# A change to a kernel

A Trainium2 kernel in Tile. Each change is traced through the code before it is run; then its result is given, and at the end why.

## The reference

~~~python
import math
import jax, jax.numpy as jnp
from jax import lax
import numpy as np
D_MODEL = 1024
BATCH = 1
SEQ = 1024
DEPTH = 1
BRANCH_WIDTH = D_MODEL
N_BRANCHES = 3
CHUNK = 128
GMLP_GROUPS = 8
GMLP_GROUP_DIM = BRANCH_WIDTH // GMLP_GROUPS
CONV_WIDTH = 31
XATTN_HEADS = 4
XATTN_HEAD_DIM = BRANCH_WIDTH // XATTN_HEADS
MEM_LEN = 256
OFF_A_U = 0
OFF_A_V = OFF_A_U + BRANCH_WIDTH
OFF_A_G = OFF_A_V + BRANCH_WIDTH
OFF_B_A = OFF_A_G + BRANCH_WIDTH
OFF_B_B = OFF_B_A + BRANCH_WIDTH
OFF_B_G = OFF_B_B + BRANCH_WIDTH
OFF_C_Q = OFF_B_G + BRANCH_WIDTH
OFF_C_G = OFF_C_Q + BRANCH_WIDTH
OFF_MERGE = OFF_C_G + BRANCH_WIDTH
N_IN = OFF_MERGE + N_BRANCHES * D_MODEL
RMS_EPS = 1e-6
LN_EPS = 1e-5
kernel_name = "hybrid_gmlp_conformer_xattn_gated_merge"
def rms_norm(x, g):
    xf = x.astype(jnp.float32)
    y = xf * lax.rsqrt(jnp.mean(xf * xf, axis=-1, keepdims=True) + RMS_EPS)
    return (y * g.astype(jnp.float32)).astype(x.dtype)
def layer_norm(x, g, b):
    xf = x.astype(jnp.float32)
    mu = jnp.mean(xf, axis=-1, keepdims=True)
    xc = xf - mu
    var = jnp.mean(xc * xc, axis=-1, keepdims=True)
    y = xc * lax.rsqrt(var + LN_EPS)
    return (y * g.astype(jnp.float32) + b.astype(jnp.float32)).astype(x.dtype)
def gmlp_spatial_gate(u, v, w_s, b_s):
    bsz, seq, width = v.shape
    n_chunks = seq // CHUNK
    mask = jnp.tril(jnp.ones((CHUNK, CHUNK), dtype=bool))
    ws = jnp.where(mask[None], w_s, 0.0).astype(v.dtype)
    vr = v.reshape(bsz, n_chunks, CHUNK, GMLP_GROUPS, GMLP_GROUP_DIM)
    sv = jnp.einsum('gts,bcsgd->bctgd', ws, vr) + b_s.T.astype(v.dtype)[None, None, :, :, None]
    return u * sv.reshape(bsz, seq, width)
def causal_depthwise_conv(x, w, b):
    k = w.astype(x.dtype)[:, None, :]
    y = lax.conv_general_dilated(
        x, k, window_strides=(1,), padding=[(CONV_WIDTH - 1, 0)],
        dimension_numbers=('NWC', 'WIO', 'NWC'), feature_group_count=x.shape[-1])
    return y + b.astype(x.dtype)
def memory_cross_attention(q, mem_n, w_kv):
    bsz, seq, _ = q.shape
    kv = jnp.einsum('bmd,de->bme', mem_n, w_kv).reshape(bsz, MEM_LEN, 2, XATTN_HEADS, XATTN_HEAD_DIM)
    k, v = kv[:, :, 0], kv[:, :, 1]
    qh = q.reshape(bsz, seq, XATTN_HEADS, XATTN_HEAD_DIM)
    scores = jnp.einsum('bshd,bmhd->bhsm', qh.astype(jnp.float32), k.astype(jnp.float32))
    probs = jax.nn.softmax(scores * (1.0 / math.sqrt(XATTN_HEAD_DIM)), axis=-1).astype(v.dtype)
    out = jnp.einsum('bhsm,bmhd->bshd', probs, v)
    return out.reshape(bsz, seq, BRANCH_WIDTH)
def setup_inputs(seed: int = 0) -> dict:
    key = jax.random.key(seed)
    ks = jax.random.split(key, 20)
    f32 = jnp.float32
    nrm = lambda k, shape, scale: jax.random.normal(k, shape, f32) * scale
    return {
        "x": nrm(ks[0], (BATCH, SEQ, D_MODEL), 1.0),
        "mem": nrm(ks[1], (BATCH, MEM_LEN, D_MODEL), 1.0),
        "norm_g": 1.0 + nrm(ks[2], (DEPTH, D_MODEL), 0.02),
        "mem_norm_g": 1.0 + nrm(ks[3], (DEPTH, D_MODEL), 0.02),
        "w_in": nrm(ks[4], (DEPTH, D_MODEL, N_IN), D_MODEL ** -0.5),
        "gmlp_ln_g": 1.0 + nrm(ks[5], (DEPTH, BRANCH_WIDTH), 0.02),
        "gmlp_ln_b": nrm(ks[6], (DEPTH, BRANCH_WIDTH), 0.02),
        "w_s": nrm(ks[7], (DEPTH, GMLP_GROUPS, CHUNK, CHUNK), CHUNK ** -0.5),
        "b_s": 1.0 + nrm(ks[8], (DEPTH, GMLP_GROUPS, CHUNK), 0.02),
        "conv_w": nrm(ks[9], (DEPTH, CONV_WIDTH, BRANCH_WIDTH), CONV_WIDTH ** -0.5),
        "conv_b": nrm(ks[10], (DEPTH, BRANCH_WIDTH), 0.02),
        "conv_ln_g": 1.0 + nrm(ks[11], (DEPTH, BRANCH_WIDTH), 0.02),
        "conv_ln_b": nrm(ks[12], (DEPTH, BRANCH_WIDTH), 0.02),
        "w_kv": nrm(ks[13], (DEPTH, D_MODEL, 2 * BRANCH_WIDTH), D_MODEL ** -0.5),
        "w_branch": nrm(ks[14], (DEPTH, N_BRANCHES, BRANCH_WIDTH, D_MODEL), BRANCH_WIDTH ** -0.5),
        "w_out": nrm(ks[15], (DEPTH, D_MODEL, D_MODEL), D_MODEL ** -0.5),
        "final_norm_g": 1.0 + nrm(ks[16], (D_MODEL,), 0.02),
    }
def reference(x, mem, norm_g, mem_norm_g, w_in, gmlp_ln_g, gmlp_ln_b, w_s, b_s,
              conv_w, conv_b, conv_ln_g, conv_ln_b, w_kv, w_branch, w_out, final_norm_g):
    W = BRANCH_WIDTH
    for l in range(DEPTH):
        h = rms_norm(x, norm_g[l])
        z = jnp.einsum('bsd,de->bse', h, w_in[l])
        u = jax.nn.gelu(z[..., OFF_A_U:OFF_A_U + W])
        v = layer_norm(jax.nn.gelu(z[..., OFF_A_V:OFF_A_V + W]), gmlp_ln_g[l], gmlp_ln_b[l])
        br_a = gmlp_spatial_gate(u, v, w_s[l], b_s[l]) * jax.nn.silu(z[..., OFF_A_G:OFF_A_G + W])
        glu = z[..., OFF_B_A:OFF_B_A + W] * jax.nn.sigmoid(z[..., OFF_B_B:OFF_B_B + W])
        c = causal_depthwise_conv(glu, conv_w[l], conv_b[l])
        c = jax.nn.silu(layer_norm(c, conv_ln_g[l], conv_ln_b[l]))
        br_b = c * jax.nn.silu(z[..., OFF_B_G:OFF_B_G + W])
        mem_n = rms_norm(mem, mem_norm_g[l])
        att = memory_cross_attention(z[..., OFF_C_Q:OFF_C_Q + W], mem_n, w_kv[l])
        br_c = att * jax.nn.silu(z[..., OFF_C_G:OFF_C_G + W])
        branches = jnp.stack([br_a, br_b, br_c], axis=2)
        proj = jnp.einsum('bsnw,nwd->bsnd', branches, w_branch[l])
        gates = jax.nn.sigmoid(z[..., OFF_MERGE:OFF_MERGE + N_BRANCHES * D_MODEL]).reshape(
            x.shape[0], x.shape[1], N_BRANCHES, D_MODEL)
        merged = jnp.einsum('bsnd,bsnd->bsd', gates, proj)
        x = x + jnp.einsum('bsd,de->bse', merged, w_out[l])
    return rms_norm(x, final_norm_g)
_first_inputs = setup_inputs
def setup_inputs(seed=0):
    import zlib
    import numpy as np
    out = dict(_first_inputs(seed))
    spreads = {}
    factors = {'norm_g': 5.557,
     'mem_norm_g': 8.0,
     'gmlp_ln_g': 8.0,
     'gmlp_ln_b': 8.0,
     'b_s': 8.0,
     'conv_b': 8.0,
     'conv_ln_g': 8.0,
     'conv_ln_b': 8.0,
     'final_norm_g': 2.86}
    for name, (base, spread) in spreads.items():
        noise = np.random.default_rng([zlib.crc32(name.encode()), seed]).standard_normal(out[name].shape)
        drawn = base * np.exp(spread * noise) if base else spread * noise
        out[name] = __import__('jax').numpy.asarray(drawn.astype(out[name].dtype))
    for name, factor in factors.items():
        out[name] = (out[name] * factor).astype(out[name].dtype)
    return out
_narrow_inputs = setup_inputs
def setup_inputs(seed=0):
    out = dict(_narrow_inputs(seed))
    wider = {'gmlp_ln_g': 5.64,
     'gmlp_ln_b': 5.6,
     'b_s': 4.4,
     'conv_b': 9.62,
     'conv_ln_g': 12.0,
     'conv_ln_b': 12.0,
     'final_norm_g': 3.23}
    for name, times in wider.items():
        mean = out[name].mean()
        out[name] = (mean + times * (out[name] - mean)).astype(out[name].dtype)
    return out
_drawn_inputs = setup_inputs
def setup_inputs(seed=0):
    import zlib
    import numpy as np
    out = dict(_drawn_inputs(seed))
    spreads = {}
    factors = {}
    for name, (base, spread) in spreads.items():
        noise = np.random.default_rng([zlib.crc32(name.encode()), seed]).standard_normal(out[name].shape)
        drawn = base * np.exp(spread * noise) if base else spread * noise
        out[name] = __import__('jax').numpy.asarray(drawn.astype(out[name].dtype))
    for name, factor in factors.items():
        out[name] = (out[name] * factor).astype(out[name].dtype)
    return out
~~~

## The kernel

This version passes the check below. Parts that the changes do not touch are left out, as marked.

~~~python
from contextlib import ExitStack
import concourse.bass as bass
import concourse.tile as tile
from concourse import mybir
from concourse.masks import make_identity
from concourse._compat import with_exitstack
F32 = mybir.dt.float32
F32R = mybir.dt.float32r
AF = mybir.ActivationFunctionType
ALU = mybir.AluOpType
AX = mybir.AxisListType
PSUM = bass.MemoryType.PSUM
DRAM = bass.MemoryType.DRAM
P = 128
D = 1024
S = 1024
KT = D // P
TT = S // P
H = 512
M = 256
MT = M // P
HEADS = 4
HD = 256
TAPS = 31
PAD = TAPS - 1
RMS_EPS = 1e-6
LN_EPS = 1e-5
BLK_U, BLK_V, BLK_GA, BLK_BA, BLK_BB, BLK_GB, BLK_Q, BLK_GC, BLK_M0 = range(9)
(COL_NORM, COL_MEMN, COL_CLG, COL_CLB, COL_CB, COL_LNG, COL_LNB) = range(0, 56, 8)
COL_CW = 56
NCOL = COL_CW + KT * TAPS
@with_exitstack
def trunk(ctx, tc, xt, x, memt, wf, wv, wkf, wkv, wbr, wb1, wo, wst, bs, cols, fng, out):
    nc = tc.nc
    V, A, G, T = nc.vector, nc.scalar, nc.gpsimd, nc.tensor
    const = ctx.enter_context(tc.tile_pool(name="const", bufs=1))
    wpool = ctx.enter_context(tc.tile_pool(name="wpool", bufs=2))
    slots = ctx.enter_context(tc.tile_pool(name="slots", bufs=NSLOT))
    small = ctx.enter_context(tc.tile_pool(name="small", bufs=2))
    dram = ctx.enter_context(tc.tile_pool(name="dram", bufs=1, space=DRAM))
    ps1 = ExitStack()
    bank1 = ps1.enter_context(tc.tile_pool(name="bank1", bufs=8, space=PSUM))
    uid = [0]
    def nm(s):
        uid[0] += 1
        return f"{s}_{uid[0]}"
    def slot(dt=F32, shape=(P, 1024), s="s"):
        return slots.tile(list(shape), dt, tag="slot", name=nm(s))
    def op(shape=(P, 2, H), s="op"):
        return wpool.tile(list(shape), F32R, tag="op", name=nm(s), bufs=NOP)
    def half(s="u"):
        return wpool.tile([P, H], F32, tag="half", name=nm(s), bufs=NHALF)
    def bank(s="b"):
        return bank1.tile([P, H], F32, tag="b", name=nm(s))
    def f(ap):
        return ap.bitcast(F32)
    def split(src, hi, lo):
        A.copy(hi, src)
        V.tensor_tensor(lo, src, f(hi), ALU.subtract)
    def keep(ins):
        tc.keep_in_program_order(ins)
    def raw_load(src, pin=False):
        raw = wpool.tile([P, 1024], F32, tag="raw", name=nm("raw"), bufs=NRAW)
        ins = nc.sync.dma_start(out=raw, in_=src)
        if pin:
            keep(ins)
        return raw
    def wchunk(src, raw=None):
        hi, lo = op((P, 1024), "whi"), op((P, 1024), "wlo")
        split(raw_load(src) if raw is None else raw, hi, lo)
        return hi, lo
    def flat(ps):
        return ps.rearrange("p a b -> p (a b)")
    def rsqrt(a, w):
        s = small.tile([P, w], F32, tag=f"rs_s{w}", name=nm("rs_s"))
        y = small.tile([P, w], F32, tag=f"rs_y{w}", name=nm("rs_y"))
        t = small.tile([P, w], F32, tag=f"rs_t{w}", name=nm("rs_t"))
        A.activation(out=s, in_=a, func=AF.Sqrt)
        V.reciprocal(out=y, in_=s)
        V.tensor_tensor(t, y, y, ALU.mult)
        V.tensor_tensor(t, t, a, ALU.mult)
        V.tensor_scalar(t, t, -0.5, 1.5, ALU.mult, ALU.add)
        V.tensor_tensor(y, y, t, ALU.mult)
        return y
    def mean_rsqrt(ssum, n, eps, ps):
        for i in range(n):
            T.matmul(ps[:, i:i + 1], ssum[:, i * P:(i + 1) * P], ones[:, 0:1], start=True, stop=True)
        a = small.tile([P, n], F32, tag=f"ms{n}", name=nm("ms"))
        V.tensor_scalar(a, ps[:, :n], 1.0 / D, eps, ALU.mult, ALU.add)
        return rsqrt(a, n)
    def spread(r, n, dst, mk):
        for i0 in range(0, n, 4):
            w = min(4, n - i0)
            ps = mk()
            for i in range(w):
                dg = small.tile([P, P], F32, tag="dg", name=nm("dg"), bufs=4)
                V.tensor_scalar(dg, ident, r[:, i0 + i:i0 + i + 1], None, ALU.mult)
                T.matmul(ps[:, i * P:(i + 1) * P], ones, dg, start=True, stop=True)
            A.copy(dst[:, i0 * P:(i0 + w) * P], ps[:, :w * P])
    def sumsq(src, acc_tile, first, w):
        if first:
            A.activation(out=acc_tile, in_=src, func=AF.Square)
        else:
            sq = slot(shape=(P, w), s="sq")
            A.activation(out=sq, in_=src, func=AF.Square)
            V.tensor_tensor(acc_tile, acc_tile, sq, ALU.add)
    def store(dst, src):
        G.dma_start(out=dst, in_=src)
    def load(src, dt=F32, shape=(P, 1024), s="ld", eng=None):
        t = slot(dt, shape, s)
        (eng or (nc.sync if dt == F32 else G)).dma_start(out=t, in_=src)
        return t
    def spill(s, dt=F32, shape=(P, S)):
        return dram.tile(list(shape), dt, name=nm(s))
    ones = const.tile([P, P], F32, name="ones")
    G.memset(ones, 1.0)
    onesd = const.tile([P, P], F32, name="onesd")
    G.memset(onesd, 1.0 / D)
    ident = const.tile([P, P], F32, name="ident")
    make_identity(nc, ident)
    col = const.tile([P, NCOL], F32, name="col")
    A.dma_start(out=col, in_=cols)
    def c1(base, k):
        return col[:, base + k:base + k + 1]
    ahead = []
    def kv_ahead(n):
        i = len(ahead)
        while i < min(n, 2 * KT):
            t = slot(s="kvraw")
            keep(nc.sync.dma_start(out=t, in_=wkf[i] if i < KT else wkv[i - KT]))
            ahead.append(t)
            i += 1
    ahead.append(slot(s="kvraw"))
    mraw = [slot(shape=(P, 4, M), s="mraw") for _ in range(2)]
    keep(nc.sync.dma_start(out=ahead[0][:, :H], in_=wkf[0][:, :H]))
    keep(nc.sync.dma_start(out=mraw[0][:, :2, :], in_=memt[0][:, :2, :]))
    keep(nc.sync.dma_start(out=mraw[0][:, 2:, :], in_=memt[0][:, 2:, :]))
    keep(nc.sync.dma_start(out=ahead[0][:, H:], in_=wkf[0][:, H:]))
    keep(nc.sync.dma_start(out=mraw[1], in_=memt[1]))
    kv_ahead(2)
    xr = [None] * KT
    def x_load(k):
        xr[k] = slot(s="xr")
        keep(nc.sync.dma_start(out=xr[k], in_=xt[k]))
# ... lines 145 to 149 left out
        src = mraw[k // 4][:, k % 4, :]
        A.activation(out=mhi[k], in_=src, func=AF.Copy, scale=c1(COL_MEMN, k))
        V.scalar_tensor_tensor(out=mlo[k], in0=src, scalar=c1(COL_MEMN, k), in1=f(mhi[k]),
                               op0=ALU.mult, op1=ALU.subtract)
    mrb = const.tile([P, M], F32, name="mrb")
# ... lines 155 to 159 left out
    def k_out(e, ps):
        hd, e2 = divmod(e, 2)
        if e2 == 0:
            kks[hd] = slot(F32R, (P, 2, 2, M), "k")
        kk = kks[hd]
        tmp = half("kt")
        V.tensor_tensor(tmp[:, :M], ps[:, :M], mrb, ALU.mult)
        split(tmp[:, :M], kk[:, 0, e2, :], kk[:, 1, e2, :])
        if e2 == 1:
            store(kdram[hd], f(kks.pop(hd)))
    late = []
    xg = [None] * KT
    def x_gain(k):
        v = xr[k][:, :H]
        xg[k] = slot(F32R, (P, 2, H), "xg")
        A.activation(out=xg[k][:, 0, :], in_=v, func=AF.Copy, scale=c1(COL_NORM, k))
        V.scalar_tensor_tensor(out=xg[k][:, 1, :], in0=v, scalar=c1(COL_NORM, k), in1=f(xg[k][:, 0, :]),
                               op0=ALU.mult, op1=ALU.subtract)
# ... lines 178 to 186 left out
        ps = bank()
# ... lines 188 to 205 left out
    B = [[[None] * 4 for _ in range(2)] for _ in range(2)]
    def x_norm(k, c):
        v = xr[k][:, c * H:(c + 1) * H]
        V.scalar_tensor_tensor(out=v, in0=v, scalar=c1(COL_NORM, k), in1=rb[:, c * H:(c + 1) * H],
                               op0=ALU.mult, op1=ALU.mult)
        q = slot(F32R, (P, 2, H), "B")
        split(v, q[:, 0, :], q[:, 1, :])
        B[k // 4][c][k % 4] = q
    nsq = 0
    def squares(n):
        nonlocal nsq
        for k in range(nsq, min(nsq + n, KT)):
            sumsq(xr[k], xsum, k == 0, S)
            nsq = k + 1
# ... lines 220 to 247 left out
    def combine(k):
        b11, b12 = xr[k][:, :H], xr[k][:, H:]
        b21, b22 = xr[k + 4][:, :H], xr[k + 4][:, H:]
        t1, t2 = half("t1"), half("t2")
        for lst, o, x0, x1 in ((T1, t1, b12, b11), (T2, t2, b22, t1), (T3, b12, b22, b12), (T4, b21, b21, t2)):
            V.tensor_tensor(o, x0, x1, ALU.subtract)
            q = slot(F32R, (P, 2, H), "T")
            split(o, q[:, 0, :], q[:, 1, :])
            lst.append(q)
    nx = 0
    vadram = spill("vad", shape=(TT, P, D))
    for th in range(2):
        va = [slot(s="va") for _ in range(4)]
        for ch in range(2):
            pst = [bank() for _ in range(4)]
            for c in range(4):
                hi, lo = wchunk(None, raw_load(wv[ch * 4 + c], True))
                for t in range(4):
                    ts_ = slice(t * P, (t + 1) * P)
                    for kk2 in range(2):
                        k = 2 * c + kk2
                        q = B[k // 4][1][k % 4] if th else xg[k]
                        ws = slice(kk2 * H, (kk2 + 1) * H)
                        for j, (a, w) in enumerate(((0, hi), (1, hi), (0, lo))):
                            T.matmul(pst[t], q[:, a, ts_], w[:, ws], start=(k == 0 and j == 0),
                                     stop=(k == KT - 1 and j == 2))
# ... lines 274 to 292 left out
        mv = small.tile([P, 4, 2], F32, tag="mv", name=nm("mv"))
        for t in range(4):
            st = small.tile([P, 2, 6], F32, tag="st", name=nm("st"))
# ... lines 296 to 298 left out
        va_a = small.tile([P, 4], F32, tag="vaa", name=nm("va_a"))
        V.tensor_scalar(va_a, mv[:, :, 1], LN_EPS, None, ALU.add)
        vr = rsqrt(va_a, 4)
        vm = small.tile([P, 4], F32, tag="vam", name=nm("va_m"))
        V.scalar_tensor_tensor(out=vm, in0=mv[:, :, 0], scalar=-1.0, in1=vr, op0=ALU.mult, op1=ALU.mult)
        for t in range(4):
            A.activation(out=va[t], in_=va[t], func=AF.Identity, scale=vr[:, t:t + 1], bias=vm[:, t:t + 1])
            store(vadram[th * 4 + t], va[t])
    pend = []
    def prod(ps, w, m, start, stop):
        for k in range(4):
            ks = slice(k * P, (k + 1) * P)
            for j, (a, b) in enumerate(((0, 0), (0, 1), (1, 0))):
                T.matmul(ps, w[:, a, ks], m[k][:, b, :], start=(start and k == 0 and j == 0),
                         stop=(stop and k == 3 and j == 2), skip_group_check=not start)
    def operand(src):
        o = op()
        split(src, o[:, 0, :], o[:, 1, :])
        return o
    def pair(blk, p, consume):
        r0, r1 = raw_load(wf[blk, 2 * p]), raw_load(wf[blk, 2 * p + 1])
        a11, a12, a21, a22 = r0[:, :H], r0[:, H:], r1[:, :H], r1[:, H:]
        s1, s2, s3, s4 = [wpool.tile([P, H], F32, tag="sum", name=nm("sum"), bufs=NSUM) for _ in range(4)]
        V.tensor_tensor(s1, a21, a22, ALU.add)
        V.tensor_tensor(s2, s1, a11, ALU.subtract)
        o11 = operand(a11)
        x, z = bank("x"), bank("z")
        prod(x, o11, B[0][0], True, True)
        p1 = half("p1")
        A.copy(p1, x)
        if pend:
            pend.pop(0)()
        o12 = operand(a12)
        V.tensor_tensor(s3, a11, a21, ALU.subtract)
        V.tensor_tensor(s4, a12, s2, ALU.subtract)
        prod(z, o12, B[1][0], True, True)
        ca, cb = slot(s="ca"), slot(s="cb")
        V.tensor_tensor(ca[:, :H], z, p1, ALU.add)
        if pend:
            pend.pop(0)()
        os2 = operand(s2)
        prod(x, os2, T2, False, True)
        u2 = half("u2")
        A.copy(u2, x)
        os1 = operand(s1)
        y = bank("y")
        prod(y, os1, T1, True, True)
        os3 = operand(s3)
        prod(x, os3, T3, False, True)
        u3 = half("u3")
        A.copy(u3, x)
        V.tensor_tensor(cb[:, H:], y, u3, ALU.add)
        o22 = operand(a22)
        os4 = operand(s4)
        def fin1():
            prod(x, o22, T4, False, True)
        def fin2():
            prod(y, os4, B[1][1], False, True)
            V.tensor_tensor(ca[:, H:], y, u2, ALU.add)
            consume(ca, cb, x)
        pend.extend((fin1, fin2))
    def apply(func):
        def go(ca, cb, x):
            A.activation(out=ca, in_=ca, func=func)
            A.activation(out=cb[:, :H], in_=x, func=func)
            A.activation(out=cb[:, H:], in_=cb[:, H:], func=func)
        return go
    def finish(ca, cb, x):
        A.copy(cb[:, :H], x)
    def kept(fn, then):
        def go(ca, cb, x):
            fn(ca, cb, x)
            then(ca, cb)
        return go
    todo = []
    def pump(n):
        while n and todo:
            try:
                next(todo[0])
                n -= 1
            except StopIteration:
                todo.pop(0)
    cdram = [spill("cd") for _ in range(KT)]
    csum = slot(s="csum")
    def conv(e, g):
        cw = COL_CW + e * TAPS
        a = slot(s="conv") if e else csum
        V.tensor_scalar(a, g, col[:, cw + PAD:cw + PAD + 1], c1(COL_CB, e), ALU.mult, ALU.add)
        yield
        for j in range(PAD):
            n = S - PAD + j
            V.scalar_tensor_tensor(out=a[:, PAD - j:], in0=g[:, :n], scalar=col[:, cw + j:cw + j + 1],
                                   in1=a[:, PAD - j:], op0=ALU.mult, op1=ALU.add)
            yield
        store(cdram[e], a)
        if e:
            V.tensor_tensor(csum, csum, a, ALU.add)
            yield
    def to_dram(dst):
        def go(p):
            def then(ca, cb):
                store(dst[2 * p], ca)
                store(dst[2 * p + 1], cb)
            return then
        return go
    def spills(s):
        return [spill(s) for _ in range(KT)]
# ... lines 406 to 408 left out
    def hold(key):
        def then(ca, cb):
            held[key] = (ca, cb)
        return then
    def glu(p):
        def then(ca, cb):
            for i, (c, sg) in enumerate(zip((ca, cb), held.pop("b"))):
                V.tensor_tensor(c, c, sg, ALU.mult)
                todo.append(conv(2 * p + i, c))
        return then
    gate = {}
    def spatial_load(p):
        ws = small.tile([P, 2, P], F32, tag="ws", name=nm("ws"))
        bsb = small.tile([P, 2, P], F32, tag="bsb", name=nm("bsb"))
        keep(nc.sync.dma_start(out=ws, in_=wst[:, 2 * p:2 * p + 2, :]))
        keep(nc.sync.dma_start(out=bsb.rearrange("p g t -> p (g t)"),
                               in_=bs[:, 2 * p * P:(2 * p + 2) * P].broadcast_to([P, 2 * P])))
        G.affine_select(out=ws, in_=ws, pattern=[[0, 2], [1, P]], compare_op=ALU.is_ge, fill=0.0, base=0,
                        channel_multiplier=-1)
        gate[p] = (ws, bsb)
    def spatial_bias(p):
        ws, bsb = gate[p]
        ps = bank("ws")[:, :2 * P]
        T.matmul(ps, ones, ws.rearrange("p g t -> p (g t)"), start=True, stop=True)
        for i in range(2):
            V.scalar_tensor_tensor(out=bsb[:, i, :], in0=ps[:, i * P:(i + 1) * P], scalar=c1(COL_LNB, 2 * p + i),
                                   in1=bsb[:, i, :], op0=ALU.mult, op1=ALU.add)
    def hold_u(p):
        def then(ca, cb):
            held["u"] = (ca, cb)
            spatial_bias(p)
        return then
    vas = {}
    def va_load(g):
        va = slot(shape=(P, TT, P), s="va")
        nc.sync.dma_start(out=va, in_=vadram[:, :, g * P:(g + 1) * P].rearrange("t p d -> p t d"))
        return va
    def ugate(p):
        def then(ca, cb):
            ws, bsb = gate.pop(p)
            for i, (c, u) in enumerate(zip((ca, cb), held.pop("u"))):
                V.tensor_tensor(c, c, u, ALU.mult)
                g = 2 * p + i
                va = vas.pop(g, None) or va_load(g)
                for hf in range(2):
                    ps = bank("sp")
                    for t in range(4):
                        T.matmul(ps[:, t * P:(t + 1) * P], va[:, 4 * hf + t, :], ws[:, i, :], start=True, stop=True)
                    ps4 = ps.rearrange("p (a b) -> p a b", b=P)
                    V.scalar_tensor_tensor(out=ps4, in0=ps4, scalar=c1(COL_LNG, g),
                                           in1=bsb[:, i:i + 1, :].broadcast_to([P, 4, P]),
                                           op0=ALU.mult, op1=ALU.add)
                    hs = slice(hf * H, (hf + 1) * H)
                    V.tensor_tensor(c[:, hs], c[:, hs], ps, ALU.mult)
            to_dram(udram)(p)(ca, cb)
        return then
    W11, W12, W21, W22 = range(4)
    SUMS = {"1": (W11,), "2": (W12,), "6": (W11, W21, W22), "5": (W21, W22), "7": (W11, W21), "4": (W22,),
            "3": (W11, W12, W21, W22)}
    sdram = {(i, j): [dram.tile([P, 2 * H], F32, name=nm("sw")) for _ in range(2)] for i in SUMS for j in range(2)}
    def wsum(i, j):
        t = slot(F32R, s="ws")
        for n, b in enumerate(SUMS[i]):
            src = wb1[2 * b + j]
            if n:
                G.dma_start(out=f(t), in_=src, accum_op=ALU.add)
            else:
                nc.sync.dma_start(out=f(t), in_=src)
            yield
        hi = slot(F32R, s="wsh")
        split(f(t), hi, t)
        yield
        store(sdram[i, j][0], f(hi))
        store(sdram[i, j][1], f(t))
        yield
    sums = [wsum(i, j) for i in SUMS for j in range(2)]
    def spump(n):
        while n and sums:
            try:
                next(sums[0])
                n -= 1
            except StopIteration:
                sums.pop(0)
    bra = {}
    sig, silu, gelu = apply(AF.Sigmoid), apply(AF.Silu), apply(AF.Gelu_apprx_tanh)
    for p in range(4):
        for i, (blk, fn, then) in enumerate((
            (BLK_BB, sig, hold("b")),
            (BLK_BA, finish, glu(p)),
            (BLK_U, gelu, hold_u(p)),
            (BLK_GA, silu, ugate(p)),
            (BLK_GC, silu, to_dram(sgcdram)(p)),
            (BLK_GB, silu, to_dram(sgbdram)(p)),
# ... lines 502 to 505 left out
        )):
# ... lines 507 to 509 left out
            if i == 2:
                spatial_load(p)
            spump(1)
            pair(blk, p, kept(fn, then))
            if i == 3:
                for g in range(2 * p, 2 * p + NVA):
                    vas[g] = va_load(g)
            pump(PUMP[i])
            spump(SPUMP)
    ready = {}
    order = [(n, d) for n in (0, 2) for d in range(KT)]
    raws = []
    def fetch(upto):
        for i in range(len(raws), min(upto, len(order))):
            raws.append(raw_load(wbr[order[i][0] // 2, order[i][1]], True))
    def weights(n, d):
        i = order.index((n, d))
        fetch(i + 1)
        return wchunk(None, raws[i])
    bhi, blo = [None] * KT, [None] * KT
    def branch_tile(e, val):
        bhi[e] = slot(F32R, s="bhi")
        blo[e] = slot(F32R, s="blo")
        split(val, bhi[e], blo[e])
    kv = {}
    def kv_load(hd):
        kv[hd] = (load(kdram[hd], F32R, (P, 2, 2, M), "k"), load(vdram[hd], F32R, (P, 2, MT, HD), "v"))
    for d in range(NRDY):
        ready[0, d] = weights(0, d)
    pend.pop(0)()
    for e in range(NPRE):
        branch_tile(e, bra[e])
    kv_load(0)
    pend.pop(0)()
    ps1.close()
    psum = ctx.enter_context(tc.tile_pool(name="psum", bufs=4, space=PSUM))
    def acc(shape=(P, 2, H)):
        return psum.tile(list(shape), F32, tag="acc", name=nm("acc"))
    def misc():
        return acc()[:, 0, :]
    def proj(n, d, xhi, xlo, between=None):
        hi, lo = ready.pop((n, d), None) or weights(n, d)
        fetch(order.index((n, d)) + 1 + NFETCH)
        ps = acc()
        for k in range(KT):
            if k == 4 and between:
                between()
            ks = slice(k * P, (k + 1) * P)
            for j, (w, m) in enumerate(((hi, xhi), (hi, xlo), (lo, xhi))):
                for hf in range(2):
                    T.matmul(ps[:, hf, :], w[:, ks], m[k][:, hf * H:(hf + 1) * H],
                             start=(k == 0 and j == 0), stop=(k == KT - 1 and j == 2))
        return flat(ps)
    def merge(n, d, between=None):
        g = load(gdram[n][d], s="gate")
        ps = proj(n, d, bhi, blo, between)
        V.tensor_tensor(g, ps, g, ALU.mult)
        return g
    unit = {}
    brcdram = spills("brc")
    def tokens(src, hd, tb, s):
        t = slot(shape=(P, 2, H), s=s)
        for d in range(2):
            nc.sync.dma_start(out=t[:, d, :], in_=src[2 * hd + d][:, tb * H:(tb + 1) * H])
        return t
    def att_q(n):
        hd, tb = divmod(n, 2)
        if hd not in kv:
            kv_load(hd)
        qh, ql = slot(F32R, (P, 2, H), "qh"), slot(F32R, (P, 2, H), "ql")
        for d in range(2):
            qf = wpool.tile([P, H], F32, tag="sum", name=nm("qf"), bufs=NSUM)
            nc.sync.dma_start(out=qf, in_=qdram[2 * hd + d][:, tb * H:(tb + 1) * H])
            split(qf, qh[:, d, :], ql[:, d, :])
        unit[n] = (qh, ql)
    def att_softmax(n):
        q = unit.pop(n)
        kk = kv[n // 2][0]
        ps = acc((P, 4, M))
        for i in range(4):
            for d in range(2):
                for j, (a, b) in enumerate(((0, 0), (1, 0), (0, 1))):
                    T.matmul(ps[:, i, :], q[a][:, d, i * P:(i + 1) * P], kk[:, b, d, :],
                             start=(d == 0 and j == 0), stop=(d == 1 and j == 2))
        nmx = small.tile([P, 4], F32, tag="nmx", name=nm("nmx"))
        V.tensor_reduce(out=nmx, in_=ps, axis=AX.X, op=ALU.max)
        A.mul(nmx, nmx, -1.0 / 16.0)
        ex = slot(shape=(P, 4, M), s="ex")
        sm = small.tile([P, 4], F32, tag="sm", name=nm("sm"))
        for i in range(4):
            A.activation(out=ex[:, i, :], in_=ps[:, i, :], func=AF.Exp, bias=nmx[:, i:i + 1], scale=1.0 / 16.0,
                         accum_out=sm[:, i:i + 1])
        rc = small.tile([P, 4], F32, tag="rc", name=nm("rc"))
        V.reciprocal(out=rc, in_=sm)
# ... lines 604 to 606 left out
    def att_probs(n):
        ex = unit.pop(n)
        ps = acc((P, MT, H))
        for m in range(MT):
            for i in range(4):
                T.transpose(ps[:, m, i * P:(i + 1) * P], ex[:, i, m * P:(m + 1) * P], ident)
        hi = slot(F32R, (P, MT, H), "phi")
        lo = slot(F32R, (P, MT, H), "plo")
        split(ps, hi, lo)
        unit[n] = (hi, lo)
    def att_out(n):
        hd, tb = divmod(n, 2)
        p2 = unit.pop(n)
        vv = kv[hd][1]
        sg = tokens(sgcdram, hd, tb, "sgc")
        ps = acc()
        for d in range(2):
            for m in range(MT):
                for j, (a, b) in enumerate(((0, 0), (0, 1), (1, 0))):
                    T.matmul(ps[:, d, :], vv[:, a, m, d * P:(d + 1) * P], p2[b][:, m, :],
                             start=(m == 0 and j == 0), stop=(m == MT - 1 and j == 2))
        V.tensor_tensor(sg, ps, sg, ALU.mult)
        if n < NSPILL:
            for d in range(2):
                store(brcdram[2 * hd + d][:, tb * H:(tb + 1) * H], sg[:, d, :])
        else:
            unit[n] = sg
    NU = 2 * HEADS
    def events(i):
        for n, at in enumerate(ATT):
            if at == i:
                att_softmax(n)
                if n + 1 < NU:
                    att_q(n + 1)
        for n, at in enumerate(ATT):
            if at + 2 == i:
                att_out(n)
            if at + 1 == i:
                att_probs(n)
# ... lines 646 to 657 left out
    for e in range(KT):
        if 2 * (e // 2) < NSPILL:
            branch_tile(e, load(brcdram[e], s="brc"))
        else:
            bhi[e] = slot(F32R, s="bhi")
            blo[e] = slot(F32R, s="blo")
            for tb in range(2):
                hs = slice(tb * H, (tb + 1) * H)
                split(unit[2 * (e // 2) + tb][:, e % 2, :], bhi[e][:, hs], blo[e][:, hs])
    cm = []
    csq = crb = crs = None
    def conv_rstd():
        nonlocal crs
        crs = mean_rsqrt(csq, TT, LN_EPS, misc())
    def center(e):
        V.tensor_tensor(cm[e], cm[e], csum, ALU.subtract)
        sumsq(cm[e], csq, e == 0, S)
    def normed(e):
        V.scalar_tensor_tensor(out=cm[e], in0=cm[e], scalar=c1(COL_CLG, e), in1=crb, op0=ALU.mult, op1=ALU.mult)
        A.activation(out=cm[e], in_=cm[e], func=AF.Silu, bias=c1(COL_CLB, e))
        sg = load(sgbdram[e], s="sgb", eng=G)
        V.tensor_tensor(cm[e], cm[e], sg, ALU.mult)
    for d in range(KT):
        g = merge(2, d, conv_rstd if d == 4 else None)
        V.tensor_tensor(merged[d], merged[d], g, ALU.add)
        if d == 0:
            cm = [load(cdram[e], s="cm", eng=G) for e in range(KT)]
            ps = acc()
            for hf in range(2):
                T.matmul(ps[:, hf, :], onesd, csum[:, hf * H:(hf + 1) * H], start=True, stop=True)
            A.copy(csum, flat(ps))
            csq = slot(s="csq")
        if d < 4:
            center(2 * d)
            center(2 * d + 1)
        if d == 4:
            crb = slot(s="crb")
            spread(crs, TT, crb, misc)
            normed(0)
        elif d > 4:
            for e in range(3 * d - 14, min(3 * d - 11, KT)):
                normed(e)
    def wsplit(r):
        hi, lo = slot(F32R, (P, 2, H), "ohi"), slot(F32R, (P, 2, H), "olo")
        split(r, hi, lo)
        return hi, lo
    def wpair(o):
        return [(t[0][:, i, :], t[1][:, i, :]) for t in o for i in range(2)]
    def wbase(c):
        return wpair([wsplit(raw_load(wo[c + j], True).rearrange("p (a b) -> p a b", b=H)) for j in range(2)])
    def wraw(c):
        r = []
        for j in range(2):
            t = slot(shape=(P, 2, H), s="wr")
            keep(nc.sync.dma_start(out=t, in_=wo[c + j].rearrange("p (a b) -> p a b", b=H)))
            r.append(t)
        return r
    def swload(i, tag):
        r = []
        for j in range(2):
            hl = []
            for v in range(2):
                t = op((P, 1024), "sw") if tag else slot(F32R, s="sw")
                keep(nc.sync.dma_start(out=f(t), in_=sdram[i, j][v]))
                hl.append(t)
            r += [(hl[0][:, k * H:(k + 1) * H], hl[1][:, k * H:(k + 1) * H]) for k in range(2)]
        return r
    def top(v, neg=False):
        q = slot(F32R, (P, 2, H), "q")
        if neg:
            A.mul(q[:, 0, :], v, -1.0)
            V.scalar_tensor_tensor(out=q[:, 1, :], in0=v, scalar=-1.0, in1=f(q[:, 0, :]), op0=ALU.mult,
                                   op1=ALU.subtract)
        else:
            split(v, q[:, 0, :], q[:, 1, :])
        return q[:, 0, :], q[:, 1, :]
    def top2(v):
        hi = wpool.tile([P, H], F32R, tag="sum", name=nm("bhi"), bufs=NSUM)
        lo = wpool.tile([P, H], F32R, tag="half", name=nm("blo"), bufs=NHALF)
        split(v, hi, lo)
        return hi, lo
    def oprod(ps, a, w, start):
        for t in range(4):
            ts_ = slice(t * P, (t + 1) * P)
            for k in range(4):
                for j, (i, n) in enumerate(((0, 0), (1, 0), (0, 1))):
                    T.matmul(ps[t], a[k][i][:, ts_], w[k][n], start=(start and k == 0 and j == 0),
                             stop=(k == 3 and j == 2), skip_group_check=not start)
    def gates(r, c):
        t = []
        for j in range(2):
            g = slot(shape=(P, 2, H), s="gate")
            for v in range(2):
                nc.sync.dma_start(out=g[:, v, :], in_=gdram[1][4 * r + 2 * j + v][:, c * H:(c + 1) * H])
            t += [g[:, 0, :], g[:, 1, :]]
        return t
    def copies(ps, mk):
        r = [mk() for _ in range(4)]
        for o, v in zip(r, ps):
            A.copy(o, v)
        return r
    def blend(r, c, ps, add, o):
        g = gates(r, c)
        for t in range(4):
            v = ps[t]
            if add:
                V.tensor_tensor(add[t], v, add[t], ALU.add)
                v = add[t]
            V.tensor_tensor(g[t], v, g[t], ALU.mult)
            m = merged[4 * r + t][:, c * H:(c + 1) * H]
            V.tensor_tensor(m, m, g[t], o)
    b11, b21 = [[cm[4 * r + k][:, :H] for k in range(4)] for r in range(2)]
    b12, b22 = [[cm[4 * r + k][:, H:] for k in range(4)] for r in range(2)]
    sw1 = swload("1", True)
    o11 = [top2(v) for v in b11]
    sw2 = swload("2", False)
    pxy = [acc() for _ in range(4)]
    px, py = [[pxy[2 * i + j][:, v, :] for j in range(2) for v in range(2)] for i in range(2)]
    oprod(px, sw1, o11, True)
    o21 = [top(v) for v in b21]
    t1 = [slot(shape=(P, 2, H), s="t1") for _ in range(2)]
    t1 = [t1[k // 2][:, k % 2, :] for k in range(4)]
    for k in range(4):
        V.tensor_tensor(t1[k], b12[k], b11[k], ALU.subtract)
    p1 = [wpool.tile([P, 1024], F32, tag="raw", name=nm("p1"), bufs=NRAW) for _ in range(2)]
    p1 = copies(px, lambda it=iter(range(4)): (lambda k: p1[k // 2][:, (k % 2) * H:(k % 2 + 1) * H])(next(it)))
    oprod(py, sw2, o21, True)
    sw6 = swload("6", True)
    for k in range(4):
        V.tensor_tensor(b11[k], t1[k], b22[k], ALU.subtract)
    o6 = [top(v) for v in b11]
    blend(0, 0, py, p1, ALU.add)
    oprod(px, sw6, o6, False)
    sw5 = swload("5", False)
    o5 = [top(v, True) for v in t1]
    u2 = copies(px, lambda: wpool.tile([P, H], F32, tag="sum", name=nm("u2"), bufs=NSUM))
    oprod(py, sw5, o5, True)
    sw7 = swload("7", True)
    for k in range(4):
        V.tensor_tensor(b12[k], b22[k], b12[k], ALU.subtract)
    o7 = [top(v) for v in b12]
    oprod(px, sw7, o7, False)
    sw4 = swload("4", False)
    for k in range(4):
        V.tensor_tensor(b21[k], b11[k], b21[k], ALU.add)
    o4 = [top(v, True) for v in b21]
    u3 = copies(px, lambda: half("u3"))
    blend(1, 1, py, u3, ALU.subtract)
    oprod(px, sw4, o4, False)
    sw3 = swload("3", True)
    o3 = [top(v) for v in b22]
    w11 = wbase(0)
    blend(1, 0, px, None, ALU.subtract)
    oprod(py, sw3, o3, False)
    w21 = wbase(2)
    blend(0, 1, py, u2, ALU.add)
    gf = merged
    def gop(v):
        o = op()
        split(v, o[:, 0, :], o[:, 1, :])
        return o[:, 0, :], o[:, 1, :]
    def gop2(v):
        hi = wpool.tile([P, H], F32R, tag="sum", name=nm("ahi"), bufs=NSUM)
        lo = wpool.tile([P, H], F32R, tag="half", name=nm("alo"), bufs=NHALF)
        split(v, hi, lo)
        return hi, lo
    def quad(r, c):
        return [gf[4 * r + k][:, c * H:(c + 1) * H] for k in range(4)]
    def sub(dst, x0, x1):
        for o, u, v in zip(dst, x0, x1):
            V.tensor_tensor(o, u, v, ALU.subtract)
    ys = [None] * TT
    fs = small.tile([P, TT, 2], F32, tag="fs", name="fs", bufs=1)
    def yload(r):
        for t in range(4 * r, 4 * r + 4):
            ys[t] = slot(s="y")
            keep(nc.sync.dma_start(out=ys[t], in_=x[t * P:(t + 1) * P, :]))
    def yadd(r, c, ps, last=0):
        cs = slice(c * H, (c + 1) * H)
        for t in range(4):
            i = 4 * r + t
            v = ys[i][:, cs]
            V.tensor_tensor(v, v, ps[t], ALU.add)
            if last:
                sq = wpool.tile([P, 1024], F32, tag="raw", name=nm("fsq"), bufs=NRAW)
                A.activation(out=sq[:, :H], in_=v, func=AF.Square, accum_out=fs[:, i, c:c + 1])
                V.tensor_tensor(v, v, fg[:, cs], ALU.mult)
            if last == 2:
                a = small.tile([P, 1], F32, tag="fa", name=nm("fa"))
                V.tensor_tensor(a, fs[:, i, 0:1], fs[:, i, 1:2], ALU.add)
                V.tensor_scalar(a, a, 1.0 / D, RMS_EPS, ALU.mult, ALU.add)
                rr = rsqrt(a, 1)
                rows = slice(i * P, (i + 1) * P)
                if i == 3:
                    A.activation(out=ys[i][:, H:], in_=ys[i][:, H:], func=AF.Copy, scale=rr)
                    A.dma_start(out=out[rows, H:], in_=ys[i][:, H:])
                    V.tensor_scalar(ys[i][:, :H], ys[i][:, :H], rr, None, ALU.mult)
                    nc.sync.dma_start(out=out[rows, :H], in_=ys[i][:, :H])
                else:
                    A.activation(out=ys[i], in_=ys[i], func=AF.Copy, scale=rr)
                    nc.sync.dma_start(out=out[rows, :], in_=ys[i])
    a11, a12, a21, a22 = quad(0, 0), quad(1, 0), quad(0, 1), quad(1, 1)
    o = [gop(v) for v in a11]
    oprod(px, o, w11, True)
    o = [gop2(v) for v in a12]
    r12, r11, r22 = wraw(4), wraw(0), wraw(6)
    yload(0)
    fg = load(fng.broadcast_to([P, D]), s="fg")
    s1 = [slot(shape=(P, 2, H), s="s1") for _ in range(2)]
    s1 = [s1[k // 2][:, k % 2, :] for k in range(4)]
    for k in range(4):
        V.tensor_tensor(s1[k], a21[k], a22[k], ALU.add)
    yadd(0, 0, px)
    oprod(py, o, w21, True)
    sub(r11, r12, r11)
    t2 = [slot(shape=(P, 2, H), s="t2") for _ in range(2)]
    sub(t2, r22, r11)
    sub(a21, a11, a21)
    sub(a11, s1, a11)
    o, w = [gop(v) for v in a11], wpair([wsplit(r) for r in t2])
    yadd(0, 0, py, 1)
    oprod(px, o, w, False)
    o, w = [gop2(v) for v in s1], wpair([wsplit(r) for r in r11])
    yadd(0, 1, px)
    oprod(py, o, w, True)
    sub(r12, r22, r12)
    o, w = [gop(v) for v in a21], wpair([wsplit(r) for r in r12])
    yload(1)
    r21 = wraw(2)
    yadd(1, 1, py)
    oprod(px, o, w, False)
    sub(r21, r21, t2)
    o, w = [gop2(v) for v in a22], wpair([wsplit(r) for r in r21])
    yadd(1, 1, px, 1)
    oprod(px, o, w, False)
    sub(a12, a12, a11)
    o, w = [gop(v) for v in a12], wpair([wsplit(r) for r in r22])
    yadd(1, 0, px, 2)
    oprod(py, o, w, False)
    yadd(0, 1, py, 2)
SPUMP = 1
NVA = 2
SQ0 = 8
E0 = 2
E1 = 4
XLAG = 4
NAHEAD = 5
NSPILL = 2
ATT = (1, 3, 5, 7, 9, 11, 12, 13)
EQ = 7
NPRE = 3
NRDY = 2
NFETCH = 3
NSLOT = 39
NRAW = 3
NOP = 6
NSUM = 4
NHALF = 4
PUMPA = 8
PUMP = (6, 4, 6, 3, 6, 8, 6, 6, 5, 7)
def _pack_f(w):
    import numpy as np
    n = w.shape[1] // P
    return np.ascontiguousarray(w.reshape(KT, P, n, P).transpose(2, 1, 0, 3)).reshape(n, P, KT * P)
def _pack_t(w):
    import numpy as np
    return np.ascontiguousarray(w.reshape(4, 2, P, 2, H).transpose(3, 0, 2, 1, 4)).reshape(8, P, 2 * H)
def _col(v):
    return v.reshape(KT, P).T
def kernel(**inputs):
# ... lines 928 to 954 left out
    arrays = {k: np.ascontiguousarray(v) for k, v in arrays.items()}
    nc = bacc.Bacc("TRN2", target_bir_lowering=False, num_devices=1, dynamic_dma_scratch_size=4096)
    args = [nc.dram_tensor(k, v.shape, mybir.dt.from_np(v.dtype), kind="ExternalInput").ap() for k, v in arrays.items()]
    out = nc.dram_tensor("out_0", (S, D), F32, kind="ExternalOutput").ap()
# ... lines 959 to 963 left out
~~~

## The check

Each version is built for the chip and then run in the instruction-level simulator with its race detector on. The run must end, and the outputs must be finite and agree with the reference within bounds. A version can fail by a data race, a semaphore race, a deadlock, NaN or inf, wrong values, a read of memory that it has not written, or a refusal by the build. The simulator fills memory that was never written with NaN and refuses most reads of bytes that still belong to an earlier tile. Tile gives a tile its slot at its first write; tiles of one tag take their slots in the order in which the code first writes them, while other ready work may be reordered; a deadlock over slots is found when the kernel is built. The race detector takes semaphore waits and drains, with what follows from them, as order. Queue order serves between TensorE's matmuls and transposes, except in the row-tile case below; on another engine it does not order a compute instruction's write after an earlier compute instruction's read, whatever the distance. It also counts as data races, when nothing orders them, two engines on one PSUM bank and 32-partition quadrant, reads included; two matmuls from different row tiles of one tiling mode into one bank and quadrant; and two Pool instructions in which different Q7 cores both read or both write the same 16 partitions, the cores being counted from each operand's start partition. A wait on an engine's compute instruction covers its earlier compute instructions. Most reads of SBUF or PSUM bytes last written under another tensor's name are refused, padding included.

## Change 1, to the kernel above

~~~diff
--- before.py
+++ after.py
@@ -462,26 +462,29 @@
                     V.tensor_tensor(c[:, hs], c[:, hs], ps, ALU.mult)
             to_dram(udram)(p)(ca, cb)
         return then
-    W11, W12, W21, W22 = range(4)
-    SUMS = {"1": (W11,), "2": (W12,), "6": (W11, W21, W22), "5": (W21, W22), "7": (W11, W21), "4": (W22,),
-            "3": (W11, W12, W21, W22)}
-    sdram = {(i, j): [dram.tile([P, 2 * H], F32, name=nm("sw")) for _ in range(2)] for i in SUMS for j in range(2)}
-    def wsum(i, j):
+    SUMB = {"1": (0,), "2": (2,), "6": (0, 4, 6), "5": (4, 6), "7": (0, 4), "4": (6,), "3": (0, 2, 4, 6)}
+    SUMO = {"1": (0,), "2": (2,), "6": (0, 4, 6), "5": (0, 4), "7": (4, 6), "4": (0, 2, 4, 6), "3": (6,)}
+    sdram = {(w, i, j): [dram.tile([P, 2 * H], F32, name=nm("sw")) for _ in range(2)]
+             for w in range(2) for i in SUMB for j in range(2)}
+    unstored = []
+    def flush():
+        while unstored:
+            store(*unstored.pop(0))
+    def wsum(w, i, j):
         t = slot(F32R, s="ws")
-        for n, b in enumerate(SUMS[i]):
-            src = wb1[2 * b + j]
+        for n, b in enumerate((SUMB, SUMO)[w][i]):
+            src = (wb1, wo)[w][b + j]
             if n:
                 G.dma_start(out=f(t), in_=src, accum_op=ALU.add)
             else:
                 nc.sync.dma_start(out=f(t), in_=src)
+                flush()
             yield
         hi = slot(F32R, s="wsh")
         split(f(t), hi, t)
+        unstored.extend(((sdram[w, i, j][0], f(hi)), (sdram[w, i, j][1], f(t))))
         yield
-        store(sdram[i, j][0], f(hi))
-        store(sdram[i, j][1], f(t))
-        yield
-    sums = [wsum(i, j) for i in SUMS for j in range(2)]
+    sums = [wsum(w, i, j) for w in range(2) for i in SUMB for j in range(2)]
     def spump(n):
         while n and sums:
             try:
@@ -489,6 +492,8 @@
                 n -= 1
             except StopIteration:
                 sums.pop(0)
+                if not sums:
+                    flush()
     bra = {}
     sig, silu, gelu = apply(AF.Sigmoid), apply(AF.Silu), apply(AF.Gelu_apprx_tanh)
     for p in range(4):
@@ -697,28 +702,13 @@
         elif d > 4:
             for e in range(3 * d - 14, min(3 * d - 11, KT)):
                 normed(e)
-    def wsplit(r):
-        hi, lo = slot(F32R, (P, 2, H), "ohi"), slot(F32R, (P, 2, H), "olo")
-        split(r, hi, lo)
-        return hi, lo
-    def wpair(o):
-        return [(t[0][:, i, :], t[1][:, i, :]) for t in o for i in range(2)]
-    def wbase(c):
-        return wpair([wsplit(raw_load(wo[c + j], True).rearrange("p (a b) -> p a b", b=H)) for j in range(2)])
-    def wraw(c):
-        r = []
-        for j in range(2):
-            t = slot(shape=(P, 2, H), s="wr")
-            keep(nc.sync.dma_start(out=t, in_=wo[c + j].rearrange("p (a b) -> p a b", b=H)))
-            r.append(t)
-        return r
-    def swload(i, tag):
+    def swload(w, i, tag):
         r = []
         for j in range(2):
             hl = []
             for v in range(2):
                 t = op((P, 1024), "sw") if tag else slot(F32R, s="sw")
-                keep(nc.sync.dma_start(out=f(t), in_=sdram[i, j][v]))
+                keep(nc.sync.dma_start(out=f(t), in_=sdram[w, i, j][v]))
                 hl.append(t)
             r += [(hl[0][:, k * H:(k + 1) * H], hl[1][:, k * H:(k + 1) * H]) for k in range(2)]
         return r
@@ -768,9 +758,9 @@
             V.tensor_tensor(m, m, g[t], o)
     b11, b21 = [[cm[4 * r + k][:, :H] for k in range(4)] for r in range(2)]
     b12, b22 = [[cm[4 * r + k][:, H:] for k in range(4)] for r in range(2)]
-    sw1 = swload("1", True)
+    sw1 = swload(0, "1", True)
     o11 = [top2(v) for v in b11]
-    sw2 = swload("2", False)
+    sw2 = swload(0, "2", False)
     pxy = [acc() for _ in range(4)]
     px, py = [[pxy[2 * i + j][:, v, :] for j in range(2) for v in range(2)] for i in range(2)]
     oprod(px, sw1, o11, True)
@@ -782,34 +772,34 @@
     p1 = [wpool.tile([P, 1024], F32, tag="raw", name=nm("p1"), bufs=NRAW) for _ in range(2)]
     p1 = copies(px, lambda it=iter(range(4)): (lambda k: p1[k // 2][:, (k % 2) * H:(k % 2 + 1) * H])(next(it)))
     oprod(py, sw2, o21, True)
-    sw6 = swload("6", True)
+    sw6 = swload(0, "6", True)
     for k in range(4):
         V.tensor_tensor(b11[k], t1[k], b22[k], ALU.subtract)
     o6 = [top(v) for v in b11]
     blend(0, 0, py, p1, ALU.add)
     oprod(px, sw6, o6, False)
-    sw5 = swload("5", False)
+    sw5 = swload(0, "5", False)
     o5 = [top(v, True) for v in t1]
     u2 = copies(px, lambda: wpool.tile([P, H], F32, tag="sum", name=nm("u2"), bufs=NSUM))
     oprod(py, sw5, o5, True)
-    sw7 = swload("7", True)
+    sw7 = swload(0, "7", True)
     for k in range(4):
         V.tensor_tensor(b12[k], b22[k], b12[k], ALU.subtract)
     o7 = [top(v) for v in b12]
     oprod(px, sw7, o7, False)
-    sw4 = swload("4", False)
+    sw4 = swload(0, "4", False)
     for k in range(4):
         V.tensor_tensor(b21[k], b11[k], b21[k], ALU.add)
     o4 = [top(v, True) for v in b21]
     u3 = copies(px, lambda: half("u3"))
     blend(1, 1, py, u3, ALU.subtract)
     oprod(px, sw4, o4, False)
-    sw3 = swload("3", True)
+    sw3 = swload(0, "3", True)
     o3 = [top(v) for v in b22]
-    w11 = wbase(0)
+    w = swload(1, "1", False)
     blend(1, 0, px, None, ALU.subtract)
     oprod(py, sw3, o3, False)
-    w21 = wbase(2)
+    wn = swload(1, "2", False)
     blend(0, 1, py, u2, ALU.add)
     gf = merged
     def gop(v):
@@ -823,21 +813,21 @@
         return hi, lo
     def quad(r, c):
         return [gf[4 * r + k][:, c * H:(c + 1) * H] for k in range(4)]
-    def sub(dst, x0, x1):
-        for o, u, v in zip(dst, x0, x1):
-            V.tensor_tensor(o, u, v, ALU.subtract)
+    def sums4(dst, x0, x1, o=ALU.subtract):
+        for d, u, v in zip(dst, x0, x1):
+            V.tensor_tensor(d, u, v, o)
     ys = [None] * TT
     fs = small.tile([P, TT, 2], F32, tag="fs", name="fs", bufs=1)
     def yload(r):
         for t in range(4 * r, 4 * r + 4):
             ys[t] = slot(s="y")
             keep(nc.sync.dma_start(out=ys[t], in_=x[t * P:(t + 1) * P, :]))
-    def yadd(r, c, ps, last=0):
+    def yadd(r, c, ps, last=0, o=ALU.add):
         cs = slice(c * H, (c + 1) * H)
         for t in range(4):
             i = 4 * r + t
             v = ys[i][:, cs]
-            V.tensor_tensor(v, v, ps[t], ALU.add)
+            V.tensor_tensor(v, v, ps[t], o)
             if last:
                 sq = wpool.tile([P, 1024], F32, tag="raw", name=nm("fsq"), bufs=NRAW)
                 A.activation(out=sq[:, :H], in_=v, func=AF.Square, accum_out=fs[:, i, c:c + 1])
@@ -858,40 +848,37 @@
                     nc.sync.dma_start(out=out[rows, :], in_=ys[i])
     a11, a12, a21, a22 = quad(0, 0), quad(1, 0), quad(0, 1), quad(1, 1)
     o = [gop(v) for v in a11]
-    oprod(px, o, w11, True)
-    o = [gop2(v) for v in a12]
-    r12, r11, r22 = wraw(4), wraw(0), wraw(6)
+    oprod(px, o, w, True)
+    o, w = [gop2(v) for v in a12], wn
+    wn = swload(1, "6", False)
     yload(0)
     fg = load(fng.broadcast_to([P, D]), s="fg")
     s1 = [slot(shape=(P, 2, H), s="s1") for _ in range(2)]
     s1 = [s1[k // 2][:, k % 2, :] for k in range(4)]
-    for k in range(4):
-        V.tensor_tensor(s1[k], a21[k], a22[k], ALU.add)
+    sums4(s1, a21, a22)
+    sums4(a21, a11, a21)
+    sums4(a11, s1, a11)
     yadd(0, 0, px)
-    oprod(py, o, w21, True)
-    sub(r11, r12, r11)
-    t2 = [slot(shape=(P, 2, H), s="t2") for _ in range(2)]
-    sub(t2, r22, r11)
-    sub(a21, a11, a21)
-    sub(a11, s1, a11)
-    o, w = [gop(v) for v in a11], wpair([wsplit(r) for r in t2])
+    oprod(py, o, w, True)
+    o, w = [gop(v) for v in a11], wn
+    wn = swload(1, "5", False)
     yadd(0, 0, py, 1)
     oprod(px, o, w, False)
-    o, w = [gop2(v) for v in s1], wpair([wsplit(r) for r in r11])
-    yadd(0, 1, px)
+    o, w = [gop2(v) for v in s1], wn
+    wn = swload(1, "7", False)
+    yadd(0, 1, px, 0, ALU.subtract)
     oprod(py, o, w, True)
-    sub(r12, r22, r12)
-    o, w = [gop(v) for v in a21], wpair([wsplit(r) for r in r12])
+    o, w = [gop(v) for v in a21], wn
+    wn = swload(1, "4", False)
     yload(1)
-    r21 = wraw(2)
     yadd(1, 1, py)
     oprod(px, o, w, False)
-    sub(r21, r21, t2)
-    o, w = [gop2(v) for v in a22], wpair([wsplit(r) for r in r21])
-    yadd(1, 1, px, 1)
+    o, w = [gop2(v) for v in a22], wn
+    wn = swload(1, "3", False)
+    yadd(1, 1, px, 1, ALU.subtract)
     oprod(px, o, w, False)
-    sub(a12, a12, a11)
-    o, w = [gop(v) for v in a12], wpair([wsplit(r) for r in r22])
+    sums4(a12, a12, a11, ALU.add)
+    o, w = [gop(v) for v in a12], wn
     yadd(1, 0, px, 2)
     oprod(py, o, w, False)
     yadd(0, 1, py, 2)
~~~

### Trace

1. Hunks in diff order.
- `SUMS` becomes `SUMB` and `SUMO`. `sdram` gains a key `w` (0 for `wb1`, 1 for `wo`), so it grows from 28 to 56 DRAM tiles.
- `wsum(w, i, j)` queues its two stores in `unstored`. `flush()` sends them after the first load of the next sum. The generator loses one yield.
- `sums` grows from 14 to 28 generators. `spump` flushes when `sums` empties.
- `wsplit`, `wpair`, `wbase` and `wraw` go. `swload` takes `w`, and the seven branch calls pass 0.
- The last projection takes its weights from `swload(1, ..., False)`, 4 `slot` tiles per call. `sub` becomes `sums4`, and `yadd` gets an ALU op.
- The Winograd recombination changes its signs in `s1`, `a11`, `a12` and two `yadd` calls.

2. Block indices. `_pack_t` transposes to (column half, row pair, P, 2, H), so `wo[0:2]` is B11, `wo[2:4]` is B21 (second contraction half), `wo[4:6]` is B12 and `wo[6:8]` is B22. The old `wbase(0)`, `wbase(2)`, `wraw(4)` and `wraw(6)` agree with that. For `wb1` the old index was `2 * b + j`: W12 gives 2, W21 gives 4, W22 gives 6. `SUMB` holds 0, 2, 4, 6 in the same places, so the branch sums are unchanged.

3. Does the new algebra give the product? `s1` = A21-A22, then `a21` = A11-A21, then `a11` = A21-A22-A11. The copies of the old `a11` and `a12` are made by `gop` and `gop2` earlier in the code.
- `px` = A11·B11 and `py` = A12·B21. Both enter Y(0,0), which is right.
- `px` gains (A21-A22-A11)(B11+B12+B22), call the total U2; `yadd(0, 1, px, 0, ALU.subtract)` takes -U2.
- `py` restarts with (A21-A22)(B11+B12), which is P5; it enters Y(1,1).
- `px` gains (A11-A21)(B12+B22), giving U3. Its coefficients are A21-A22 on B11, -A22 on B12 and -A22 on B22. P5-U3 leaves A21·B12+A22·B22, right for Y(1,1).
- `px` gains A22(B11+B21+B12+B22): A21·B11+A22·B21 remains, right for Y(1,0).
- `py` gains (A12+A21-A22-A11)·B22. With -U2 the total is A11·B12+A12·B22, right for Y(0,1).

The signs and blocks are correct, provided every `sdram[1, ...]` tile holds its sum. The `last` flags keep their order: (0,0) then (0,1), and (1,1) then (1,0).

4. Pairing of `w` and `wn`. The loads go "1", "2", "6", "5", "7", "4", "3". The uses are: `oprod(px, o, w)` with "1", `py` with "2", `px` "6", `py` "5", `px` "7", `px` "4", `py` "3". Each rebinding `o, w = ..., wn` precedes the next `swload`, so the pairs match step 3.

5. Slots in the tail. At the fullest printed point there are up to 8 for `merged`, 8 for `ys`, 1 for `fg`, 2 for `s1`, and two or three weight sets of 4: about 31 against `NSLOT = 39`. Earlier, at `swload(1, "1", False)`, `merged` (8), `o3` (4) and two gates are alive with the 4 new tiles. `gop` needs 4 of the 6 `op` slots: its first two tiles can take the two that `sw3` does not hold, its last two need slots that `sw3` frees; `gop2` takes `sum` and `half` after `u2` and `u3` are consumed. No cycle shows.

6. Delayed stores inside the pair loop. The next `wsum` writes `t` while the previous `t` and `hi` await their stores, one slot more than before; `flush()` follows in the same step and needs nothing later. The accumulating DMA `G.dma_start(out=f(t), in_=src, accum_op=ALU.add)` stays on GpSimd, which the Trainium skill's DMA page requires, and its order on `t` is a tile dependency.

7. Does every `sums` generator finish? A generator yields once per block loaded and once after the split. The `SUMB` lengths are 1, 1, 3, 2, 2, 1, 4, total 14; with 7 splits that is 21 per `j`, so 42 for two. The `SUMO` lengths in key order 1, 2, 6, 5, 7, 4, 3 are 1, 1, 3, 2, 2, 4, 1, again 14, so 42. All 28 generators need 84 yields. The old code needed (14 + 7 + 7) * 2 = 56.

8. How many steps are pumped? The printed loop calls `spump(1)` and then `spump(SPUMP)` per pair, with `SPUMP = 1`. The reference has 11 column blocks in `w_in`; the V block has its own loop, so 10 entries remain, which agrees with the ten values of `PUMP`. Four values of `p` give 40 pairs and 80 steps. A `StopIteration` does not reduce `n`, so 80 steps are exactly 80 yields: enough for 56, four short of 84.

9. Where does it stop? Calls 1 and 2 are the load and split of (0, "1", 0). Call 3 meets `StopIteration`, pops, loads (0, "1", 1), and `flush()` stores the first pair. Call 42 is the split of (0, "3", 1); call 43 loads (1, "1", 0) and flushes it, so the branch sums all reach DRAM. (1, "4", 0) has 5 yields, 71 to 75, and (1, "4", 1) has 76 to 80. Call 80 therefore performs the split of (1, "4", 1) and extends `unstored`. Yields 81 to 84 belong to (1, "3", 0) and (1, "3", 1), and are not pumped.

10. Does anything else drain the queue? The `if not sums: flush()` line is reached only when the last generator is popped, and two remain. No `spump` or `flush` call appears in the printed code after the pair loop. Lines 507 to 509 and 646 to 657 are left out; whether one of them pumps cannot be read, and the verdict rests on the printed calls.

11. Consequence. `swload(1, "4", False)` issues `nc.sync.dma_start(out=f(t), in_=sdram[w, i, j][v])`. For `j = 1` no store to those two DRAM tiles has been issued. `swload(1, "3", False)` then reads four more tiles for both `j`, whose loads were not made either. These are reads of tiles without a writer on any schedule; their bytes would feed `px` for Y(1,0) and `py` for Y(0,1).

12. Weighing. The algebra, weight pairing, tail slots and branch sums hold. The finding is the count, 84 yields against 80 printed steps, which leaves six `sdram` tiles unwritten and read. It does not depend on timing. NaN in the output would follow from the same fault, but the unwritten read comes first. Forecast: a read of never-written memory, with the hidden lines as the remaining doubt.

Verdict before the run: it reads memory that it has not written, or goes out of bounds (chance of passing: 14 in 100).

### Result

The version produced NaN or inf.

~~~text
NonfiniteError: sw_399_1593 has 131072 nan elements, 100%
~~~

## Trying a fix

Steps 8 to 11 found this fault. The message's 131072 elements at 100% fit one whole unwritten `sw` tile of 128 by 1024; `sw_399_1593` is likely one of the six left without a store. The missing four yields and the final `flush()` must follow the pair loop.

~~~diff
--- before.py
+++ after.py
@@ -522,4 +522,6 @@
             pump(PUMP[i])
             spump(SPUMP)
+    while sums:
+        spump(1)
     ready = {}
     order = [(n, d) for n in (0, 2) for d in range(KT)]
~~~

The loop runs yields 81 to 84, then meets the last `StopIteration`, which empties `sums` and flushes the final pair, so all 56 `sdram` tiles have a writer before the tail reads them. The new risk is slot pressure after the last pair: a sum holds at most `t`, `hi` and the previous two tiles, as inside the loop, and no new `ca` or `cb` is taken. A hidden second fault, numerical or in left-out lines, remains possible. Chance of passing: 86 in 100.

The patched version passed the check.

The run confirms that the missing yields and the last `flush()` were the fault; it was not run on a chip. The patch cures it and keeps the whole change. The last sums are issued with no pair between them. "must follow the pair loop" is too strong: `SPUMP = 2` would give 120 steps inside the loop, enough by count. Both counts rest on ten entries, inferred past left-out lines.

## Why change 1 failed

The rule comes from the code and the check: an `sdram` tile has data only if its `wsum` generator was pumped through its split and `flush()` was then called, and memory never written holds NaN. Before the change the 80 printed steps exceeded the 56 yields needed, so every store was issued. By the code a chip would also multiply unwritten DRAM bytes, so its outputs would be wrong.

The trace in hindsight. The cause was right, but the predicted symptom was not: the result is reported as NaN. Steps 7 to 11 decided it. Step 10 is off by one in "two remain": (1, "4", 1) has made its last yield but is not yet popped, so three generators are still in `sums`, two of them unstarted; its conclusion that the last `flush()` is not reached stands.

Step 12 is wrong only in its forecast of the report: the message names a tile that is all NaN and no refused read. The read of unwritten bytes that it describes did happen.

Step 8 inferred ten entries per `p`, since part of the list is left out, and step 10 noted hidden lines. The failing run and the patched version's pass together bear out that no hidden line completed the pumping. The algebra of step 3 recounts correctly, and the patched version, which keeps it, passed.

To carry over. When work spread over a pumped generator grows, count its total yields against the pump calls in the loop, and check that the last deferred stores are flushed before the first load that reads them.
